# A change to a kernel

A Trainium2 kernel in raw Bass. Each change is traced through the code before it is run; then its result is given, and at the end why.

## The inputs

From the reference program:

~~~python
D_MODEL = 2048
BATCH = 1
SEQ = 256
DEPTH = 1
MIX_WIDTH = D_MODEL
DIFF_WIDTH = MIX_WIDTH // 2
SB_WIDTH = MIX_WIDTH - DIFF_WIDTH
DIFF_HEADS = 4
DIFF_QK_DIM = DIFF_WIDTH // (2 * DIFF_HEADS)
DIFF_V_DIM = 2 * DIFF_QK_DIM
SB_HEADS = 8
SB_HEAD_DIM = SB_WIDTH // SB_HEADS
D_FF = ((8 * D_MODEL // 3 + 255) // 256) * 256
ROPE_THETA = 500000.0
ROPE_DIM = DIFF_QK_DIM // 4
Q_BLOCK = 128
EPS = 1e-5
DIFF_QK_COLS = DIFF_HEADS * DIFF_QK_DIM
DIFF_V_COLS = DIFF_HEADS * DIFF_V_DIM
IN_COLS = 4 * DIFF_QK_COLS + DIFF_V_COLS + 3 * SB_WIDTH
kernel_name = "hybrid_diffattn_stickbreaking_macaron"
_drawn_inputs = setup_inputs
def setup_inputs(seed: int = 0) -> dict:
    key = jax.random.key(seed)
    ks = jax.random.split(key, 24)
    f32 = jnp.float32
    nrm = lambda k, shape, s: jax.random.normal(k, shape, f32) * s
    gain = lambda k, n: 1.0 + 0.01 * jax.random.normal(k, (DEPTH, n), f32)
    return {
        "x": jax.random.normal(ks[0], (BATCH, SEQ, D_MODEL), f32),
        "ffn1_norm": gain(ks[1], D_MODEL),
        "ffn1_w_gate": nrm(ks[2], (DEPTH, D_MODEL, D_FF), D_MODEL ** -0.5),
        "ffn1_w_up": nrm(ks[3], (DEPTH, D_MODEL, D_FF), D_MODEL ** -0.5),
        "ffn1_w_down": nrm(ks[4], (DEPTH, D_FF, D_MODEL), D_FF ** -0.5),
        "mix_norm": gain(ks[5], D_MODEL),
        "w_in": nrm(ks[6], (DEPTH, D_MODEL, IN_COLS), D_MODEL ** -0.5),
        "q_norm": gain(ks[7], DIFF_QK_DIM),
        "k_norm": gain(ks[8], DIFF_QK_DIM),
        "lambda_q1": nrm(ks[9], (DEPTH, DIFF_QK_DIM), 0.1),
        "lambda_k1": nrm(ks[10], (DEPTH, DIFF_QK_DIM), 0.1),
        "lambda_q2": nrm(ks[11], (DEPTH, DIFF_QK_DIM), 0.1),
        "lambda_k2": nrm(ks[12], (DEPTH, DIFF_QK_DIM), 0.1),
        "subln": gain(ks[13], DIFF_V_DIM),
        "w_out": nrm(ks[14], (DEPTH, MIX_WIDTH, D_MODEL), MIX_WIDTH ** -0.5),
        "ffn2_norm": gain(ks[15], D_MODEL),
        "ffn2_w_gate": nrm(ks[16], (DEPTH, D_MODEL, D_FF), D_MODEL ** -0.5),
        "ffn2_w_up": nrm(ks[17], (DEPTH, D_MODEL, D_FF), D_MODEL ** -0.5),
        "ffn2_w_down": nrm(ks[18], (DEPTH, D_FF, D_MODEL), D_FF ** -0.5),
        "final_norm": gain(ks[19], D_MODEL),
    }
def setup_inputs(seed=0):
    import zlib
    import numpy as np
    out = dict(_drawn_inputs(seed))
    spreads = {}
    factors = {'ffn1_norm': 8.0,
     'mix_norm': 5.838,
     'q_norm': 23.653,
     'k_norm': 23.969,
     'lambda_q1': 3.513,
     'subln': 64.0,
     'ffn2_norm': 44.51,
     'final_norm': 33.894,
     'lambda_q2': 6.841,
     'lambda_k2': 3.734}
    for name, (base, spread) in spreads.items():
        noise = np.random.default_rng([zlib.crc32(name.encode()), seed]).standard_normal(out[name].shape)
        drawn = base * np.exp(spread * noise) if base else spread * noise
        out[name] = __import__('jax').numpy.asarray(drawn.astype(out[name].dtype))
    for name, factor in factors.items():
        out[name] = (out[name] * factor).astype(out[name].dtype)
    return out
~~~

## The kernel

This version passes the check below. Parts that the changes do not touch are left out, as marked.

~~~python
from contextlib import ExitStack
import concourse.bass as bass
from concourse import mybir
F32 = mybir.dt.float32
F32R = mybir.dt.float32r
ALU = mybir.AluOpType
ACT = mybir.ActivationFunctionType
AX_X = mybir.AxisListType.X
P = 128
STRIP = 256
EPS = 1e-5
LAMBDA_INIT = 0.2
NEG = -1e30
# ... lines 14 to 19 left out
NORM_MIX, NORM_FFN2, NORM_FINAL = 1, 2, 3
# ... lines 21 to 26 left out
def hybrid_layer(nc, x_t, params, consts, ffn1_gate, ffn1_up, ffn1_down, w_in, w_out,
                 ffn2_gate, ffn2_up, ffn2_down, out_t):
    D = w_out.shape[1]
    FF = ffn1_gate.shape[1]
    T = x_t.shape[2]
# ... lines 32 to 43 left out
    def plan_ffn(gate, up, down, norm_in, norm_out):
        nonlocal s, g, r
        for part, (f0, n) in enumerate(ff_parts):
# ... lines 47 to 50 left out
            phases.append({"kind": "residual", "s0": s, "r0": r, "bodies": NS // 2, "kn": n, "k0": 2 * f0,
                           "w": down, "g0": g - n, "factor": 0.5, "norm": norm_out if last else None})
            s, r = s + NS, r + NS
    plan_ffn(ffn1_gate, ffn1_up, ffn1_down, 0, NORM_MIX)
    phases.append({"kind": "mix", "s0": s, "bodies": 12, "kn": HALF_K})
    s += 24
    phases.append({"kind": "residual", "s0": s, "r0": r, "bodies": NS // 2, "kn": HALF_K, "k0": 0,
                   "w": w_out, "g0": None, "factor": 1.0, "norm": NORM_FFN2})
    s, r = s + NS, r + NS
    plan_ffn(ffn2_gate, ffn2_up, ffn2_down, NORM_FFN2, NORM_FINAL)
    for n, ph in enumerate(phases):
        ph["next_kn"] = phases[n + 1]["kn"] if n + 1 < len(phases) else None
    QK = D // 4
    SBW = D // 2
    mix_strips = []
    for p in range(2):
        for t in range(4):
            mix_strips.append(("diff_qk", 4 * p + t, (t * QK) // STRIP + p))
        for h in range(2):
            mix_strips.append(("diff_v", 2 * p + h, (4 * QK) // STRIP + 2 * p + h))
    sb0 = (4 * QK + SBW) // STRIP
    sb = lambda kind, p: (("sb_v", 4 + p, sb0 + 2 * (SBW // STRIP) + p) if kind == "v" else
                          ("sb_qk", 2 * p + (kind == "k"), sb0 + (kind == "k") * (SBW // STRIP) + p))
# ... lines 74 to 91 stand in the diff
                        for b in banks[step[0]] if any(b in banks[e[0]] for e in order[:n])}
    with ExitStack() as ctx:
        def sbuf(name, shape, dt=F32):
            return ctx.enter_context(nc.sbuf_tensor(name, [P, *shape], dt))
        def sem(name):
            return ctx.enter_context(nc.semaphore(name))
        x_res = sbuf("x_res", [NS, 2, T])
        x_split = sbuf("x_split", [NS, 2, 2, T], F32R)
        h_split = sbuf("h_split", [NS, 2, 2, T], F32R)
        w_raw = sbuf("w_raw", [RAW_SLOTS, K_SLOT * STRIP])
        w_split = sbuf("w_split", [SPLIT_SLOTS, 2, K_SLOT * STRIP], F32R)
        lo_sum = sbuf("lo_sum", [2, 2, T])
        strip_sum = sbuf("strip_sum", [2, 2, T])
# ... lines 105 to 114 stand in the diff
        param_sb = sbuf("param_sb", [param_n])
        const = lambda name: const_sb[:, const_at[name][0]:const_at[name][1]]
        param = lambda name: param_sb[:, param_at[name][0]:param_at[name][1]]
        gain = param("gain").rearrange("p (n k) -> p n k", n=4)
        cos_gain = sbuf("cos_gain", [2, T])
        rot_gain = sbuf("rot_gain", [2, 32])
        subln_gain = sbuf("subln_gain", [2])
        lam_in = sbuf("lam_in", [2])
        lam_exp = sbuf("lam_exp", [2])
        lam_diff = sbuf("lam_diff", [1])
        neg_lam = sbuf("neg_lam", [1])
        warm = sbuf("warm", [1])
        qk = sbuf("qk", [4, 2, T])
        v = sbuf("v", [2, 2, STRIP])
        prob = sbuf("prob", [4, 384])
        prob_t = sbuf("prob_t", [2, 384])
# ... lines 131 to 138 stand in the diff
        inv_sum = sbuf("inv_sum", [4, 3])
        out_sq = prob[:, 0:3, :].rearrange("p a b -> p (a b)")[:, 0:1024].rearrange("p (h d t) -> p h d t", h=2, d=2)
        z = prob[:, 0:2, :]
        softplus = prob[:, 2:4, :]
        sb_weight = prob_t[:, :, :]
        psum = ctx.enter_context(nc.psum_tensor("psum", [P, 8, 512], F32))
# ... lines 145 to 160 left out
        squared = sem("squared")
        x_hi_made = sem("x_hi_made")
        x_ready = sem("x_ready")
# ... lines 164 to 169 stand in the diff
        out_ready = sem("out_ready")
        lam_ones = sem("lam_ones")
        lam_exped = sem("lam_exped")
        mix_scaled = sem("mix_scaled")
        v_ready = sem("v_ready")
        qk_squared = sem("qk_squared")
        qk_cosined = sem("qk_cosined")
        qk_normed = sem("qk_normed")
# ... lines 178 to 184 stand in the diff
        max_step = sem("max_step")
        exped = sem("exped")
        weight_step = sem("weight_step")
        turned = sem("turned")
        turn_copied = sem("turn_copied")
        values_done = sem("values_done")
        out_copied = sem("out_copied")
# ... lines 192 to 198 stand in the diff
        sb_scores_done = sem("sb_scores_done")
        sb_abs = sem("sb_abs")
# ... lines 201 to 213 left out
        lo_value = lambda c: LO_CREDIT + 2 * (c + 1)
        used_value = lambda c: USED_CREDIT + c + 1
# ... lines 216 to 221 stand in the diff
            "sb_sums": lambda n: (sb_expo, 2 * n + 1), "sb_values": lambda n: (sb_ready, n + 1),
        }
# ... lines 224 to 232 left out
        def both(ap):
            return ap.unsqueeze(1).broadcast_to([ap.shape[0], 2, ap.shape[1]])
        def weights_of(ph):
            def rows(w, strip, k0, kn):
                return w.rearrange("(k p) (s n) -> p k s n", p=P, n=STRIP)[:, k0:k0 + kn, strip, :]
# ... lines 238 to 263 left out
        @block.gpsimd
        def _(pool):
# ... lines 266 to 283 stand in the diff
                    pool.wait_ge(qk_ready, n)
                nc.gpsimd.tensor_tensor(roped[:, :, :], strip_sum[:, n % 2, :, :], both(cos_gain[:, (n % 4) // 2, :]),
# ... lines 286 to 295 stand in the diff
            rotary_cos(4)
            qk_power(4)
# ... lines 298 to 302 left out
            norm_rstd(NORM_FFN2)
            norm_rstd(NORM_FINAL)
        @block.scalar
        def _(act):
# ... lines 307 to 309 left out
            def hi_parts(c, turn, slot, kn):
                act.wait_ge(landed[slot], 16 * (turn + 1))
                act.wait_ge(chunk_used, c + 1)
                half = kn * STRIP // 2
                for h in range(2):
                    nc.scalar.activation(w_split[:, slot % 2, 0, h * half:(h + 1) * half],
                                         w_raw[:, slot, h * half:(h + 1) * half], ACT.Copy).then_inc(hi_made, 1)
            def copy_lo(s, j, factor):
                act.wait_ge(chunk_used, used_value(2 * s + 1))
                act.wait_ge(psum_freed, freed_value(s - 1))
                nc.scalar.activation(lo_sum[:, j, :, :], psum[:, 2 * j:2 * j + 2, 256:512], ACT.Copy,
                                     scale=factor).then_inc(lo_copied, 1)
            def square_and_hi(q, strip, j, n, x_wait):
# ... lines 323 to 326 left out
                nc.scalar.activation(squares[:, j, :, :], x_res[:, strip, :, :], ACT.Square).then_inc(squared, 1)
                if n != NORM_FINAL:
                    for b in range(2):
                        ins = nc.scalar.activation(x_split[:, strip, b, 0, :], x_res[:, strip, b, :], ACT.Copy,
                                                   scale=gain_by_strip[:, n, strip, b:b + 1])
                    ins.then_inc(x_hi_made, 1)
# ... lines 333 to 340 left out
            nc.scalar.activation(lam_exp[:, :], psum[:, 4, 0:2], ACT.Exp).then_inc(lam_exped, 1)
            nc.scalar.activation(warm[:, :], param_sb[:, 0:1], ACT.Silu)
            def ffn_in(ph):
                def body(i):
                    s = ph["s0"] + 2 * i
                    g = ph["g0"] + i
                    turn = ph["s0"] // 2 + i
# ... lines 348 to 359 left out
                    nc.scalar.activation(h_split[:, i, :, 0, :], strip_sum[:, 1, :, :], ACT.Copy).then_inc(hidden_hi, 1)
                loop(act, ph["bodies"], body, last=ph["kn"] != ph["next_kn"])
            def residual(ph):
                def body(i):
                    at_end = isinstance(i, int) and i == ph["bodies"] - 1
                    for j in range(2):
                        s = ph["s0"] + 2 * i + j
                        turn = ph["s0"] // 2 + i + j
# ... lines 368 to 378 left out
            def mix(ph):
                after = {cc: [] for cc in range(48)}
# ... lines 381 to 384 left out
                def exps(p):
                    act.wait_ge(max_step, 3 * p + 3)
                    for c in range(4):
                        for b, (lo, hi) in enumerate(((0, 128), (128, 384))):
                            ins = nc.scalar.activation(prob[:, c, lo:hi], prob[:, c, lo:hi], ACT.Exp,
                                                       bias=neg_max[:, c, b:b + 1], accum_out=exp_sum[:, c, b:b + 1])
                    ins.then_inc(exped, 1)
                def turn_copy(p):
                    act.wait_ge(turned, p + 1)
                    nc.scalar.activation(prob_t[:, :, :], psum[:, 4:6, 0:384], ACT.Copy).then_inc(turn_copied, 1)
                def out_copy(p):
                    act.wait_ge(values_done, p + 1)
                    got = psum[:, 6:8, :].rearrange("p h (d t) -> p h d t", d=2)
                    nc.scalar.activation(head_out[:, :, :, :], got, ACT.Copy).then_inc(out_copied, 1)
                    nc.scalar.activation(out_sq, got, ACT.Square).then_inc(out_squared, 1)
                def out_hi_parts(p):
                    act.wait_ge(out_normed, p + 1)
                    for d in range(2):
                        ins = nc.scalar.activation(h_split[:, 2 * p:2 * p + 2, d, 0, :], head_out[:, :, d, :], ACT.Copy,
                                                   scale=subln_gain[:, d:d + 1])
                    ins.then_inc(out_hi, 1)
                def sb_logs(p):
                    act.wait_ge(sb_scores_done, p + 1)
                    got = psum[:, 4:6, 0:384]
                    nc.scalar.activation(softplus, got, ACT.Abs, scale=SCALE).then_inc(sb_abs, 1)
                    nc.scalar.activation(z, got, ACT.Copy, scale=SCALE).then_inc(sb_z, 1)
                    act.wait_ge(sb_abs, p + 1)
                    nc.scalar.activation(softplus, softplus, ACT.Exp, scale=-1.0).then_inc(sb_log, 1)
# ... lines 413 to 417 left out
                def sb_hi_parts(p):
                    act.wait_ge(sb_values_done, p + 1)
                    nc.scalar.activation(h_split[:, 4 + p, :, 0, :], psum[:, 4:6, 0:256], ACT.Copy).then_inc(sb_hi, 1)
                for cc, kind, n in pe_steps:
                    if kind == "scores":
                        after[cc].append((exps, n))
                    if kind == "turn":
# ... lines 425 to 432 stand in the diff
                        after[cc].append((sb_exp, n))
                    if kind == "sb_values":
                        after[cc].append((sb_hi_parts, n))
                for m, (kind, n, _) in enumerate(mix_strips):
                    s = ph["s0"] + m
                    for half in range(2):
                        cc = 2 * m + half
                        if half:
                            if kind in ("diff_qk", "sb_qk"):
                                copy_lo(s, m % 2, 1.0)
# ... lines 443 to 452 stand in the diff
                        if half and kind == "diff_qk":
                            qk_square(n)
                        for task, p in after[cc]:
# ... lines 456 to 459 left out
        def _(dve):
            dve.sem_inc(lo_made, LO_CREDIT)
            dve.sem_inc(psum_freed, FREED_CREDIT)
            stt = nc.vector.scalar_tensor_tensor
# ... lines 464 to 471 left out
            def add_halves(s, j):
                dve.wait_ge(lo_copied, s + 1)
                nc.vector.tensor_tensor(strip_sum[:, j, :, :], psum[:, 2 * j:2 * j + 2, 0:256], lo_sum[:, j, :, :],
                                        ALU.add).then_inc(psum_freed, 1)
                dve.wait_ge(psum_freed, freed_value(s))
            def x_lo_and_sum(q, strip, j, n):
                if n != NORM_FINAL:
                    dve.wait_ge(x_hi_made, q + 1)
                    for b in range(2):
                        ins = stt(x_split[:, strip, b, 1, :], x_res[:, strip, b, :], gain_by_strip[:, n, strip, b:b + 1],
                                  x_split[:, strip, b, 0, :].bitcast(F32), ALU.mult, ALU.subtract)
                    ins.then_inc(x_ready, 1)
                dve.wait_ge(squared, q + 1)
                dve.wait_ge(squares_added, q + n + 1)
                nc.vector.tensor_tensor(square_sum[:, :, :], square_sum[:, :, :], squares[:, j, :, :],
                                        ALU.add).then_inc(squares_added, 1)
            def clear_sum():
# ... lines 489 to 499 stand in the diff
            nc.vector.tensor_tensor(lam_in[:, :], lam[:, :, 0], lam[:, :, 1], ALU.mult).then_inc(lam_ready, 1)
            nc.vector.tensor_scalar(subln_gain[:, :], param("subln"), 1.0 - LAMBDA_INIT, None, ALU.mult)
# ... lines 502 to 508 left out
            for n, name in enumerate(("q_norm", "k_norm")):
                nc.vector.tensor_scalar(cos_gain[:, n, :], const("cos"), param(name), None, ALU.mult)
                nc.vector.tensor_scalar(rot_gain[0:32, n, :], const("rot")[0:32, :], param_sb[0:32, param_at[name][0]:param_at[name][1]],
                                        None, ALU.mult)
# ... lines 513 to 515 left out
            nc.vector.tensor_scalar(neg_lam[:, :], lam_diff[:, :], -LAMBDA_INIT, None, ALU.add).then_inc(prepared, 1)
            def scale_strip(out, j):
                nc.vector.tensor_tensor(out, strip_sum[:, j, :, :], both(rstd[:, :]), ALU.mult).then_inc(scaled, 1)
            def ffn_in(ph):
                def body(i):
                    s = ph["s0"] + 2 * i
                    g = ph["g0"] + i
                    kn = ph["kn"]
                    if ph["entry"] and isinstance(i, int) and i == 0:
# ... lines 525 to 531 stand in the diff
                    lo_parts(2 * s + 4, 0, kn)
                    add_halves(s + 1, 1)
                    scale_strip(strip_sum[:, 1, :, :], 1)
                    dve.wait_ge(silu_done, g + 1)
                    dve.wait_ge(scaled, 2 * g + 2)
                    nc.vector.tensor_tensor(strip_sum[:, 1, :, :], strip_sum[:, 1, :, :], silu_out[:, :, :],
                                            ALU.mult).then_inc(hidden_done, 1)
# ... lines 539 to 542 left out
                loop(dve, ph["bodies"], body, first=ph["entry"], last=ph["kn"] != ph["next_kn"])
            def residual(ph):
                def body(i):
                    at_end = isinstance(i, int) and i == ph["bodies"] - 1
                    for j in range(2):
# ... lines 548 to 554 left out
                        stt(x_res[:, strip, :, :], psum[:, 2 * j:2 * j + 2, 0:256], ph["factor"], x_res[:, strip, :, :],
                            ALU.mult, ALU.add).then_inc(psum_freed, 1)
                        dve.wait_ge(psum_freed, freed_value(s))
                        nc.vector.tensor_tensor(x_res[:, strip, :, :], x_res[:, strip, :, :], lo_sum[:, j, :, :],
                                                ALU.add).then_inc(res_done, 1)
                        if kn is not None:
                            lo_parts(2 * s + 3, b, kn)
                        if ph["norm"] is not None:
                            x_lo_and_sum(8 * ph["norm"] + strip, strip, j, ph["norm"])
                loop(dve, ph["bodies"], body, last=ph["kn"] != ph["next_kn"])
            def mix(ph):
# ... lines 566 to 572 stand in the diff
                    dve.wait_ge(rot_done, n + 1)
# ... lines 574 to 583 stand in the diff
                    mask = const("causal").unsqueeze(1).broadcast_to([P, 4, 384])
                    stt(prob[:, :, :], psum[:, 4:8, 0:384], SCALE, mask, ALU.mult, ALU.add).then_inc(scored, 1)
                    dve.wait_ge(scored, p + 1)
                    nc.vector.tensor_reduce(seg_max[:, :, :], prob[:, :, :].rearrange("p c (g n) -> p c g n", n=P), AX_X,
# ... lines 588 to 592 left out
                    nc.vector.tensor_scalar(neg_max[:, :, :], seg_max[:, :, 0:2], -1.0, None, ALU.mult).then_inc(max_step, 1)
                def weights(p):
# ... lines 595 to 598 left out
                    nc.vector.tensor_scalar(inv_sum[:, 2:4, 0:2], inv_sum[:, 2:4, 0:2], neg_lam[:, 0:1], None,
                                            ALU.mult).then_inc(weight_step, 1)
# ... lines 601 to 603 left out
                    segs = prob[:, :, :].rearrange("p c (g n) -> p (c g) n", n=P)
                    inv = inv_sum[:, :, :].rearrange("p c g -> p (c g)").unsqueeze(2).broadcast_to([P, 12, P])
                    nc.vector.tensor_tensor(segs, segs, inv, ALU.mult).then_inc(weight_step, 1)
                    dve.wait_ge(weight_step, step + 4)
# ... lines 608 to 620 stand in the diff
                    dve.wait_ge(out_hi, p + 1)
                    for d in range(2):
                        ins = stt(h_split[:, 2 * p:2 * p + 2, d, 1, :], head_out[:, :, d, :], subln_gain[:, d:d + 1],
                                  h_split[:, 2 * p:2 * p + 2, d, 0, :].bitcast(F32), ALU.mult, ALU.subtract)
                    ins.then_inc(diff_ready, 1)
                def diagonals(ap):
                    return ap.rearrange("p h (g n) -> p h g n", n=P)[:, :, 0:3:2, :]
                def on_diagonals(name):
                    return const(name).unsqueeze(1).unsqueeze(1).broadcast_to([P, 2, 2, P])
                def sb_softplus(p):
                    dve.wait_ge(sb_log, 2 * p + 2)
                    stt(softplus, z, 0.0, softplus, ALU.max, ALU.add).then_inc(sb_soft, 1)
                    dve.wait_ge(sb_soft, 2 * p + 1)
                    nc.vector.tensor_tensor(diagonals(softplus), diagonals(softplus), on_diagonals("strict"),
                                            ALU.mult).then_inc(sb_soft, 1)
                def sb_exponent(p):
                    dve.wait_ge(sb_sums_done, p + 1)
                    nc.vector.tensor_tensor(sb_weight, z, psum[:, 6:8, 0:384], ALU.subtract).then_inc(sb_expo, 1)
                    dve.wait_ge(sb_expo, 2 * p + 1)
                    nc.vector.tensor_tensor(diagonals(sb_weight), diagonals(sb_weight), on_diagonals("strict_neg"),
                                            ALU.add).then_inc(sb_expo, 1)
                def sb_lo_parts(p):
                    dve.wait_ge(sb_hi, p + 1)
                    nc.vector.tensor_tensor(h_split[:, 4 + p, :, 1, :], psum[:, 4:6, 0:256],
                                            h_split[:, 4 + p, :, 0, :].bitcast(F32), ALU.subtract).then_inc(sb_ready, 1)
                for cc, kind, n in pe_steps:
                    if kind == "norm":
# ... lines 648 to 661 stand in the diff
                        after[cc].append((sb_exponent, n))
                    if kind == "sb_values":
                        after[cc].append((sb_lo_parts, n))
                for m, (kind, n, _) in enumerate(mix_strips):
                    s = ph["s0"] + m
                    j = m % 2
                    for half in range(2):
                        cc = 2 * m + half
                        if half:
# ... lines 671 to 677 stand in the diff
                            else:
# ... lines 679 to 685 stand in the diff
                                ins.then_inc(psum_freed, 1)
                        c = 2 * ph["s0"] + cc + 2
                        lo_parts(c, c % 4, HALF_K)
                        for task, p in after[cc]:
                            task(p)
# ... lines 691 to 697 stand in the diff
                    ins = stt(x_res[:, strip, b, :], x_res[:, strip, b, :], gain_by_strip[:, NORM_FINAL, strip, b:b + 1],
                              rstd[:, :], ALU.mult, ALU.mult)
                if strip % 2:
                    ins.then_inc(out_ready, 1)
        @block.tensor
        def _(pe):
            pe.sem_inc(chunk_used, USED_CREDIT)
            mm = nc.tensor.matmul
            def hi_lo_products(out, first, last, stationary, moving, moving_hi):
                def high():
                    return mm(out, stationary[0], moving, start=first, stop=last)
                def low():
                    return mm(out[:, 256:512], stationary[1], moving_hi, start=False, stop=False)
# ... lines 711 to 715 left out
            def chunk(c, slot, j, kn, second, left, before_last=None, still=False):
                pe.wait_ge(lo_made, lo_value(c))
                w = w_split[:, slot % 2, :, 0:kn * STRIP].rearrange("p l (k n) -> p l k n", n=STRIP)
                for b in range(2):
                    cols = slice(b * P, (b + 1) * P)
                    for k in range(kn):
# ... lines 722 to 726 left out
                        if still:
                            ins = hi_lo_products(psum[:, 2 * j + b, :], first, last,
                                                 (a[:, 0, cols], a[:, 1, cols]), w[:, :, k, :], w[:, 0, k, :])
                        else:
                            ins = hi_lo_products(psum[:, 2 * j + b, :], first, last,
                                                 (w[:, 0, k, cols], w[:, 1, k, cols]), a, a[:, 0, :])
                ins.then_inc(chunk_used, 1)
            def x_block(second):
                return lambda k: x_split[:, (HALF_K * second + k) // 2, k % 2, :, :]
            def wait_banks(kind, n):
                for e in sorted(before[(kind, n)]):
                    pe.wait_ge(*bank_freed[e[0]](e[1]))
# ... lines 739 to 752 stand in the diff
                    s = ph["s0"] + 2 * i
                    pe.wait_ge(psum_freed, s + 1)
                    pe.wait_ge(x_ready, 8 * n + 4)
                    chunk(2 * s, 0, 0, ph["kn"], False, x_block(0))
                    if ph["entry"] and isinstance(i, int) and i == 0:
# ... lines 758 to 763 stand in the diff
                loop(pe, ph["bodies"], body, first=ph["entry"])
            def residual(ph):
# ... lines 766 to 768 left out
                if ph["g0"] is not None:
                    ready = ((hidden_ready, ph["g0"] + kn // 2), (hidden_ready, ph["g0"] + kn))
                else:
                    ready = ((diff_ready, 2), (sb_ready, 4))
                def body(i):
                    for j in range(2):
                        s = ph["s0"] + 2 * i + j
                        pe.wait_ge(psum_freed, s + 1)
                        pe.wait_ge(*ready[0])
# ... lines 778 to 782 left out
                        chunk(2 * s + 1, 2 * j + 1, j, kn, True, h_block(1), before_last=ready[1])
                loop(pe, ph["bodies"], body)
            def qk_norm(n):
# ... lines 786 to 792 stand in the diff
                pe.wait_ge(qk_ready, 4 * p + 4)
                wait_banks("scores", p)
                for c in range(4):
                    q, k = qk[:, c // 2, c % 2, :], qk[:, 2 + c // 2, c % 2, :]
                    mm(psum[:, 4 + c, 0:P], q[:, 0:P], k[:, 0:P], start=True, stop=True)
                    ins = mm(psum[:, 4 + c, P:384], q[:, P:T], k, start=True, stop=True)
                ins.then_inc(scores_done, 1)
            def turn(p):
                pe.wait_ge(weight_step, 5 * p + 5)
                wait_banks("turn", p)
                for h in range(2):
                    for b in range(3):
                        ins = nc.tensor.transpose(psum[:, 4 + h, b * P:(b + 1) * P], prob[:, h, b * P:(b + 1) * P],
                                                  const("ident"))
                ins.then_inc(turned, 1)
            def weighted_values(out, v0, v1, weights):
                mm(out, v0, weights[:, 0:T], start=True, stop=False)
                return mm(out[:, P:T], v1, weights[:, T:384], start=False, stop=True)
            def values(p):
# ... lines 812 to 814 left out
                wait_banks("values", p)
                for h in range(2):
                    for d in range(2):
                        cols = slice(d * P, (d + 1) * P)
                        ins = weighted_values(psum[:, 6 + h, d * T:(d + 1) * T], v[:, 0, h, cols], v[:, 1, h, cols],
                                              prob_t[:, h, :])
                ins.then_inc(values_done, 1)
# ... lines 822 to 830 stand in the diff
                wait_banks("sb_scores", p)
                for h in range(2):
                    q, k = qk[:, 0, h, :], qk[:, 1, h, :]
                    mm(psum[:, 4 + h, 0:T], k[:, 0:P], q, start=True, stop=True)
                    ins = mm(psum[:, 4 + h, T:384], k[:, P:T], q[:, P:T], start=True, stop=True)
                ins.then_inc(sb_scores_done, 1)
            def sb_sums(p):
                pe.wait_ge(sb_soft, 2 * p + 2)
                wait_banks("sb_sums", p)
                for h in range(2):
                    mm(psum[:, 6 + h, 0:384], const("tri"), softplus[:, h, :], start=True, stop=False)
                    ins = mm(psum[:, 6 + h, P:T], const("ones"), softplus[:, h, T:384], start=False, stop=True)
                ins.then_inc(sb_sums_done, 1)
            def sb_values(p):
                pe.wait_ge(sb_weights, p + 1)
                m = next(m for m, e in enumerate(mix_strips) if e[:2] == ("sb_v", 4 + p))
                pe.wait_ge(psum_freed, freed_value(mix_s0 + m))
                wait_banks("sb_values", p)
                for h in range(2):
                    cols = slice(h * P, (h + 1) * P)
# ... lines 851 to 857 stand in the diff
                    s = ph["s0"] + m
                    for half in range(2):
                        if half == 0:
                            pe.wait_ge(psum_freed, s + 1)
                        if m == 0:
                            pe.wait_ge(x_ready, 8 * NORM_MIX + 4 + 4 * half)
                        c = 2 * s + half
                        chunk(c, c % 4, m % 2, HALF_K, half == 1, x_block(half), still=kind in ("diff_v", "sb_v"))
                        for cc, step, n in pe_steps:
                            if cc == 2 * m + half:
                                steps[step](n)
            pe.wait_ge(consts_landed, 16)
            pe.wait_ge(lam_ready, 1)
            mm(psum[:, 4, 0:2], const("ones"), lam_in[:, :], start=True, stop=True).then_inc(lam_ones, 1)
# ... lines 872 to 877 stand in the diff
    c = {"ones": np.ones((P, P)), "ident": np.eye(P), "tri": key[:, None] >= key[None, :]}
    diag = np.where(key[:, None] >= key[None, :], 0.0, NEG)
    c["causal"] = np.concatenate([diag, np.zeros((P, P)), diag], axis=1)
    after = key[None, :] > key[:, None]
    c["strict"] = after
    c["strict_neg"] = np.where(after, 0.0, NEG)
    inv_freq = np.float32(500000.0) ** (-np.arange(0, 32, 2, dtype=np.float32) / np.float32(32))
    ang = (tok.astype(np.float32)[None, :] * inv_freq[:, None]).astype(np.float32)
    c["cos"] = np.concatenate([np.cos(ang), np.cos(ang), np.ones((P - 32, 256))], axis=0)
    c["sin"] = np.concatenate([np.sin(ang), np.sin(ang), np.zeros((P - 32, 256))], axis=0)
    rot = np.zeros((P, 32))
# ... lines 889 to 892 left out
    c["minus_half"] = np.full((P, 1), -0.5)
    return np.ascontiguousarray(np.concatenate([np.asarray(c[n], np.float32) for n in CONST_COLS], axis=1))
def kernel(x, ffn1_norm, ffn1_w_gate, ffn1_w_up, ffn1_w_down, mix_norm, w_in, q_norm, k_norm, lambda_q1, lambda_k1,
# ... lines 896 to 899 left out
    _, tokens, width = x.shape
    blocks = width // P
    x_t = np.ascontiguousarray(np.asarray(x)[0].T.reshape(blocks, P, tokens).transpose(1, 0, 2))
# ... lines 903 to 917 left out
~~~

## The check

Each version is built for the chip and then run in the instruction-level simulator with its race detector on. The run must end, and the outputs must be finite and agree with the reference within bounds. A version can fail by a data race, a semaphore race, a deadlock, NaN or inf, wrong values, a read of memory that it has not written, or a refusal by the build. The simulator fills memory that was never written with NaN and refuses most reads of bytes that still belong to an earlier tile.

## Change 1, to the kernel above

~~~diff
--- before.py
+++ after.py
@@ -74,18 +74,20 @@
     for kind, p in (("q", 0), ("k", 0), ("v", 0), ("q", 1), ("k", 1), ("v", 1),
                     ("q", 2), ("k", 2), ("q", 3), ("k", 3), ("v", 2), ("v", 3)):
         mix_strips.append(sb(kind, p))
-    pe_steps = [(0, "norm", NORM_MIX)]
-    pe_steps += [(2 * m + 2, "qk_norm", n) for n, m in enumerate((0, 1, 2, 3, 6, 7, 8, 9))]
+    pe_steps = [(0, "norm", NORM_MIX), (1, "norm_spread", NORM_MIX)]
+    for n, m in enumerate((0, 1, 2, 3, 6, 7, 8, 9)):
+        pe_steps += [(2 * m + 2, "qk_norm", n), (2 * m + 3, "qk_spread", n)]
     for p in range(2):
         pe_steps += [(12 * p + 10, "scores", p), (12 * p + 13, "turn", p), (12 * p + 14, "values", p),
-                     (12 * p + 15, "out_norm", p)]
+                     (12 * p + 15, "out_norm", p), (12 * p + 16, "out_spread", p)]
     for p, (a, b, c) in enumerate(((28, 30, 32), (34, 36, 38), (40, 42, 46), (44, 46, 47))):
         pe_steps += [(a, "sb_scores", p), (b, "sb_sums", p), (c, "sb_values", p)]
     rank = {"values": 0, "sb_values": 0}
     pe_steps.sort(key=lambda e: (e[0], rank.get(e[1], 1)))
-    banks = {"lambda": "X", "norm": "X", "qk_norm": "X", "scores": "XY", "turn": "X", "values": "Y",
-             "out_norm": "X", "sb_scores": "X", "sb_sums": "Y", "sb_values": "X"}
-    order = [("lambda", 0), ("norm", 0)] + [e[1:] for e in pe_steps] + [("norm", NORM_FFN2), ("norm", NORM_FINAL)]
+    banks = {"lambda": "X", "norm": "X", "norm_spread": "Y", "qk_norm": "X", "qk_spread": "Y", "scores": "XY",
+             "turn": "X", "values": "Y", "out_norm": "X", "out_spread": "Y", "sb_scores": "X", "sb_sums": "Y", "sb_values": "X"}
+    order = [("lambda", 0), ("norm", 0), ("norm_spread", 0)] + [e[1:] for e in pe_steps]
+    order += [(kind, n) for n in (NORM_FFN2, NORM_FINAL) for kind in ("norm", "norm_spread")]
     before = {}
     for n, step in enumerate(order):
         before[step] = {next(e for e in reversed(order[:n]) if b in banks[e[0]])
@@ -105,10 +107,10 @@
         squares = sbuf("squares", [2, 2, T])
         silu_out = sbuf("silu_out", [2, T])
         square_sum = sbuf("square_sum", [2, T])
-        mean_sq = sbuf("mean_sq", [T])
+        mean_sq = sbuf("mean_sq", [4])
+        diag = sbuf("diag", [4, P])
         rstd = sbuf("rstd", [T])
-        mean_sq_tok = sbuf("mean_sq_tok", [4])
-        rstd_tok = sbuf("rstd_tok", [4])
+        rstd_tok = sbuf("rstd_tok", [2])
         const_at, const_n = columns(CONST_COLS)
         param_at, param_n = columns(PARAM_COLS)
         const_sb = sbuf("const_sb", [const_n])
@@ -131,8 +133,8 @@
         head_out = sbuf("head_out", [2, 2, T])
         roped = sbuf("roped", [2, T])
         rot_sin = sbuf("rot_sin", [2, T])
-        qk_mean = sbuf("qk_mean", [2, T])
-        qk_rstd = sbuf("qk_rstd", [2, T])
+        head_mean = sbuf("head_mean", [4])
+        head_rstd = sbuf("head_rstd", [4])
         seg_max = sbuf("seg_max", [4, 3])
         neg_max = sbuf("neg_max", [4, 2])
         exp_sum = sbuf("exp_sum", [4, 2])
@@ -164,6 +166,9 @@
         squares_added = sem("squares_added")
         norm_done = sem("norm_done")
         norm_mean = sem("norm_mean")
+        norm_power = sem("norm_power")
+        norm_diag = sem("norm_diag")
+        norm_spread_done = sem("norm_spread_done")
         norm_ready = sem("norm_ready")
         prepared = sem("prepared")
         lam_ready = sem("lam_ready")
@@ -178,7 +183,9 @@
         qk_mean_done = sem("qk_mean_done")
         rot_done = sem("rot_done")
         qk_roped = sem("qk_roped")
-        qk_rstd_done = sem("qk_rstd_done")
+        qk_power_done = sem("qk_power_done")
+        qk_diag = sem("qk_diag")
+        qk_spread_done = sem("qk_spread_done")
         qk_ready = sem("qk_ready")
         scores_done = sem("scores_done")
         scored = sem("scored")
@@ -192,7 +199,9 @@
         out_squared = sem("out_squared")
         out_summed = sem("out_summed")
         out_mean = sem("out_mean")
-        out_rstd = sem("out_rstd")
+        out_power_done = sem("out_power_done")
+        out_diag = sem("out_diag")
+        out_spread_done = sem("out_spread_done")
         out_normed = sem("out_normed")
         out_hi = sem("out_hi")
         diff_ready = sem("diff_ready")
@@ -216,6 +225,8 @@
         freed_value = lambda s: FREED_CREDIT + s + 1
         bank_freed = {
             "lambda": lambda n: (lam_exped, 1), "norm": lambda n: (norm_mean, n + 1),
+            "norm_spread": lambda n: (norm_ready, n + 1), "qk_spread": lambda n: (qk_ready, n + 1),
+            "out_spread": lambda n: (out_normed, n + 1),
             "qk_norm": lambda n: (rot_done, n + 1), "scores": lambda n: (scored, n + 1),
             "turn": lambda n: (turn_copied, n + 1), "values": lambda n: (out_squared, n + 1),
             "out_norm": lambda n: (out_mean, n + 1), "sb_scores": lambda n: (sb_z, n + 1),
@@ -266,18 +277,14 @@
             pool.dma_start(param_sb[:, :], params).then_inc(params_landed, 16)
             pool.dma_start(const_sb[:, :], consts).then_inc(consts_landed, 16)
             pool.wait_ge(consts_landed, 16)
-            def power(out, in_, shape, done):
-                nc.gpsimd.tensor_tensor(out, in_, const("minus_half").broadcast_to(shape), ALU.pow).then_inc(done, 1)
+            def power(out, in_, done):
+                nc.gpsimd.tensor_tensor(out, in_, const("minus_half").broadcast_to(out.shape), ALU.pow).then_inc(done, 1)
             def norm_rstd(n):
                 pool.wait_ge(norm_mean, n + 1)
-                if n in (NORM_MIX, NORM_FINAL):
-                    nc.gpsimd.tensor_tensor(rstd_tok[:, :], mean_sq_tok[:, :],
-                                            const("minus_half").broadcast_to([P, 4]), ALU.pow)
-                power(rstd[:, :], mean_sq[:, :], [P, T], norm_ready)
+                power(rstd_tok[:, :], mean_sq[:, 0:2], norm_power)
             norm_rstd(0)
             norm_rstd(NORM_MIX)
             pool.wait_ge(prepared, 1)
-            half3 = const("minus_half").unsqueeze(1).broadcast_to([P, 2, T])
             def rotary_cos(n):
                 pool.wait_ge(mix_scaled, n + 1)
                 if n:
@@ -286,10 +293,10 @@
                                         ALU.mult).then_inc(qk_cosined, 1)
             def qk_power(n):
                 pool.wait_ge(qk_mean_done, n + 1)
-                nc.gpsimd.tensor_tensor(qk_rstd[:, :, :], qk_mean[:, :, :], half3, ALU.pow).then_inc(qk_rstd_done, 1)
+                power(head_rstd[:, :], head_mean[:, :], qk_power_done)
             def out_power(p):
                 pool.wait_ge(out_mean, p + 1)
-                nc.gpsimd.tensor_tensor(qk_rstd[:, :, :], qk_mean[:, :, :], half3, ALU.pow).then_inc(out_rstd, 1)
+                power(head_rstd[:, :], head_mean[:, :], out_power_done)
             for n in range(4):
                 rotary_cos(n)
                 qk_power(n)
@@ -425,8 +432,8 @@
                         after[cc].append((turn_copy, n))
                     if kind == "values":
                         after[cc].append((out_copy, n))
-                    if kind == "out_norm":
-                        after[cc + 1].append((out_hi_parts, n))
+                    if kind == "out_spread":
+                        after[cc].append((out_hi_parts, n))
                     if kind == "sb_scores":
                         after[cc].append((sb_logs, n))
                     if kind == "sb_sums":
@@ -443,10 +450,10 @@
                             else:
                                 act.wait_ge(chunk_used, used_value(2 * s + 1))
                                 act.wait_ge(psum_freed, freed_value(s - 1))
-                                act.wait_ge(norm_ready, NORM_MIX + 1)
+                                act.wait_ge(norm_power, NORM_MIX + 1)
                                 for b in range(2):
                                     ins = nc.scalar.activation(lo_sum[:, m % 2, b, :], psum[:, 2 * (m % 2) + b, 256:512],
-                                                               ACT.Copy, scale=rstd_tok[:, 2 * b:2 * b + 1])
+                                                               ACT.Copy, scale=rstd_tok[:, b:b + 1])
                                 ins.then_inc(lo_copied, 1)
                         c = 2 * ph["s0"] + cc + 2
                         hi_parts(c, c // 4, c % 4, HALF_K)
@@ -489,11 +496,18 @@
                 nc.vector.memset(square_sum[:, :, :], 0.0).then_inc(squares_added, 1)
             def norm_means(n):
                 dve.wait_ge(norm_done, n + 1)
-                if n in (NORM_MIX, NORM_FINAL):
-                    nc.vector.tensor_scalar(mean_sq_tok[:, :], psum[:, 5, 0:4], 1.0 / D, EPS, ALU.mult, ALU.add)
-                nc.vector.tensor_scalar(mean_sq[:, :], psum[:, 4, 0:T], 1.0 / D, EPS, ALU.mult, ALU.add).then_inc(norm_mean, 1)
+                nc.vector.tensor_scalar(mean_sq[:, 0:2], psum[:, 4, 0:2], 1.0 / D, EPS, ALU.mult, ALU.add).then_inc(norm_mean, 1)
                 if n != NORM_FINAL:
                     clear_sum()
+                dve.wait_ge(norm_power, n + 1)
+                diagonal(2, rstd_tok[:, :], norm_diag)
+            def diagonal(blocks, values, done):
+                nc.vector.tensor_tensor(diag[:, 0:blocks, :], const("ident").unsqueeze(1).broadcast_to([P, blocks, P]),
+                                        values.unsqueeze(2).broadcast_to([P, blocks, P]), ALU.mult).then_inc(done, 1)
+            def norm_copy(n):
+                dve.wait_ge(norm_spread_done, n + 1)
+                nc.vector.tensor_copy(rstd[:, :], psum[:, 6, 0:T]).then_inc(norm_ready, 1)
+                dve.wait_ge(norm_ready, n + 1)
             clear_sum()
             dve.wait_ge(params_landed, 16)
             lam = param("lambda").rearrange("p (a b) -> p a b", b=2)
@@ -525,7 +539,8 @@
                         norm_means(ph["norm"])
                     lo_parts(2 * s + 2, 2, kn)
                     add_halves(s, 0)
-                    dve.wait_ge(norm_ready, ph["norm"] + 1)
+                    if ph["entry"] and isinstance(i, int) and i == 0:
+                        norm_copy(ph["norm"])
                     scale_strip(strip_sum[:, 0, :, :], 0)
                     lo_parts(2 * s + 3, 3, kn)
                     kn = ph["next_kn"] if isinstance(i, int) and i == ph["bodies"] - 1 else kn
@@ -566,7 +581,7 @@
                 after = {cc: [] for cc in range(50)}
                 def rotary(n):
                     dve.wait_ge(qk_normed, n + 1)
-                    nc.vector.tensor_scalar(qk_mean[:, :, :], psum[:, 4, :].rearrange("p (h t) -> p h t", h=2), 1.0 / P, EPS,
+                    nc.vector.tensor_scalar(head_mean[:, :], psum[:, 4, 0:4], 1.0 / P, EPS,
                                             ALU.mult, ALU.add).then_inc(qk_mean_done, 1)
                     nc.vector.tensor_tensor(rot_sin[0:32, :, :], psum[0:32, 5, :].rearrange("p (h t) -> p h t", h=2),
                                             both(const("sin")[0:32, :]), ALU.mult).then_inc(rot_done, 1)
@@ -574,10 +589,14 @@
                     dve.wait_ge(qk_cosined, n + 1)
                     nc.vector.tensor_tensor(roped[0:32, :, :], roped[0:32, :, :], rot_sin[0:32, :, :],
                                             ALU.add).then_inc(qk_roped, 1)
+                    dve.wait_ge(qk_power_done, n + 1)
+                    diagonal(4, head_rstd[:, :], qk_diag)
+                def spread_rstd():
+                    return psum[:, 6, :].rearrange("p (h t) -> p h t", h=2)
                 def qk_finish(n):
-                    dve.wait_ge(qk_rstd_done, n + 1)
+                    dve.wait_ge(qk_spread_done, n + 1)
                     dve.wait_ge(qk_roped, n + 1)
-                    nc.vector.tensor_tensor(qk[:, n % 4, :, :], roped[:, :, :], qk_rstd[:, :, :],
+                    nc.vector.tensor_tensor(qk[:, n % 4, :, :], roped[:, :, :], spread_rstd(),
                                             ALU.mult).then_inc(qk_ready, 1)
                 def maxima(p):
                     dve.wait_ge(scores_done, p + 1)
@@ -608,13 +627,15 @@
                     nc.vector.tensor_tensor(prob[:, 0:2, :], prob[:, 0:2, :], prob[:, 2:4, :], ALU.add).then_inc(weight_step, 1)
                 def out_means(p):
                     dve.wait_ge(out_summed, p + 1)
-                    nc.vector.tensor_scalar(qk_mean[:, :, :], psum[:, 4:6, 0:T], 1.0 / (2 * P), EPS, ALU.mult,
+                    nc.vector.tensor_scalar(head_mean[:, :], psum[:, 4, 0:4], 1.0 / (2 * P), EPS, ALU.mult,
                                             ALU.add).then_inc(out_mean, 1)
+                    dve.wait_ge(out_power_done, p + 1)
+                    diagonal(4, head_rstd[:, :], out_diag)
                 def out_finish(p):
-                    dve.wait_ge(out_rstd, p + 1)
+                    dve.wait_ge(out_spread_done, p + 1)
                     dve.wait_ge(out_copied, p + 1)
                     for h in range(2):
-                        ins = nc.vector.tensor_tensor(head_out[:, h, :, :], head_out[:, h, :, :], both(qk_rstd[:, h, :]),
+                        ins = nc.vector.tensor_tensor(head_out[:, h, :, :], head_out[:, h, :, :], both(psum[:, 6, h * T:(h + 1) * T]),
                                                       ALU.mult)
                     ins.then_inc(out_normed, 1)
                 def out_lo_parts(p):
@@ -648,14 +669,16 @@
                         after[cc].append((norm_means, n))
                     if kind == "qk_norm":
                         after[cc].append((rotary, n))
-                        after[cc + 1].append((qk_finish, n))
+                    if kind == "qk_spread":
+                        after[cc].append((qk_finish, n))
                     if kind == "scores":
                         after[cc].append((maxima, n))
                         after[cc + 1].append((weights, n))
                     if kind == "out_norm":
                         after[cc].append((out_means, n))
-                        after[cc + 1].append((out_finish, n))
-                        after[cc + 1].append((out_lo_parts, n))
+                    if kind == "out_spread":
+                        after[cc].append((out_finish, n))
+                        after[cc].append((out_lo_parts, n))
                     if kind == "sb_scores":
                         after[cc].append((sb_softplus, n))
                     if kind == "sb_sums":
@@ -671,7 +694,7 @@
                             if kind in ("diff_qk", "sb_qk"):
                                 add_halves(s, j)
                                 if m == 0:
-                                    dve.wait_ge(norm_ready, NORM_MIX + 1)
+                                    norm_copy(NORM_MIX)
                                 out = strip_sum[:, j, :, :] if kind == "diff_qk" else qk[:, n % 2, :, :]
                                 nc.vector.tensor_tensor(out, strip_sum[:, j, :, :], both(rstd[:, :]),
                                                         ALU.mult).then_inc(mix_scaled, 1)
@@ -679,7 +702,7 @@
                                 dve.wait_ge(lo_copied, s + 1)
                                 for b in range(2):
                                     out = v[:, b, n % 2, :] if kind == "diff_v" else v[:, b, 0, :]
-                                    ins = stt(out, psum[:, 2 * j + b, 0:256], rstd_tok[:, 2 * b:2 * b + 1],
+                                    ins = stt(out, psum[:, 2 * j + b, 0:256], rstd_tok[:, b:b + 1],
                                               lo_sum[:, j, b, :], ALU.mult, ALU.add)
                                     if b == 0:
                                         ins.then_inc(v_ready, 1)
@@ -691,7 +714,7 @@
             for ph in phases:
                 {"ffn_in": ffn_in, "residual": residual, "mix": mix}[ph["kind"]](ph)
             norm_means(NORM_FINAL)
-            dve.wait_ge(norm_ready, NORM_FINAL + 1)
+            norm_copy(NORM_FINAL)
             dve.wait_ge(squared, 8 * 4)
             for strip in range(NS):
                 for b in range(2):
@@ -739,14 +762,22 @@
             def norm(n):
                 pe.wait_ge(squares_added, 9 * n + 9)
                 wait_banks("norm", n)
-                for b in range(2):
-                    ins = mm(psum[:, 4, 0:T], const("ones"), square_sum[:, b, :], start=b == 0, stop=b == 1)
-                if n in (NORM_MIX, NORM_FINAL):
-                    for t in range(2):
-                        for b in range(2):
-                            ins = mm(psum[:, 5, 2 * t:2 * t + 2], square_sum[:, b, t * P:(t + 1) * P],
-                                     const("ones")[:, 0:2], start=b == 0, stop=b == 1)
+                for t in range(2):
+                    for b in range(2):
+                        ins = mm(psum[:, 4, t:t + 1], square_sum[:, b, t * P:(t + 1) * P], const("ones")[:, 0:1],
+                                 start=b == 0, stop=b == 1)
                 ins.then_inc(norm_done, 1)
+            def spread(kind, n, blocks, ready, done):
+                pe.wait_ge(ready, n + 1)
+                wait_banks(kind, n)
+                mm(psum[:, 6, 0:blocks * P], const("ones"), diag[:, 0:blocks, :].rearrange("p b t -> p (b t)"),
+                   start=True, stop=True).then_inc(done, 1)
+            def norm_spread(n):
+                spread("norm_spread", n, 2, norm_diag, norm_spread_done)
+            def qk_spread(n):
+                spread("qk_spread", n, 4, qk_diag, qk_spread_done)
+            def out_spread(p):
+                spread("out_spread", p, 4, out_diag, out_spread_done)
             def ffn_in(ph):
                 n = ph["norm"]
                 def body(i):
@@ -758,6 +789,8 @@
                         norm(n)
                     pe.wait_ge(x_ready, 8 * n + 8)
                     chunk(2 * s + 1, 1, 0, ph["kn"], True, x_block(1))
+                    if ph["entry"] and isinstance(i, int) and i == 0:
+                        norm_spread(n)
                     pe.wait_ge(psum_freed, s + 2)
                     chunk(2 * s + 2, 2, 1, ph["kn"], False, x_block(0))
                     chunk(2 * s + 3, 3, 1, ph["kn"], True, x_block(1))
@@ -786,7 +819,9 @@
                 pe.wait_ge(qk_squared, n + 1)
                 wait_banks("qk_norm", n)
                 flat = lambda ap: ap.rearrange("p h t -> p (h t)")
-                mm(psum[:, 4, :], const("ones"), flat(squares[:, n % 2, :, :]), start=True, stop=True)
+                for b in range(4):
+                    mm(psum[:, 4, b:b + 1], squares[:, n % 2, b // 2, (b % 2) * P:(b % 2 + 1) * P], const("ones")[:, 0:1],
+                       start=True, stop=True)
                 mm(psum[0:32, 5, :], rot_gain[0:32, (n % 4) // 2, :], flat(strip_sum[0:32, n % 2, :, :]),
                    start=True, stop=True).then_inc(qk_normed, 1)
             def scores(p):
@@ -822,9 +857,10 @@
             def out_norm(p):
                 pe.wait_ge(out_squared, p + 1)
                 wait_banks("out_norm", p)
-                for h in range(2):
+                for b in range(4):
                     for d in range(2):
-                        ins = mm(psum[:, 4 + h, 0:T], const("ones"), out_sq[:, h, d, :], start=d == 0, stop=d == 1)
+                        ins = mm(psum[:, 4, b:b + 1], out_sq[:, b // 2, d, (b % 2) * P:(b % 2 + 1) * P],
+                                 const("ones")[:, 0:1], start=d == 0, stop=d == 1)
                 ins.then_inc(out_summed, 1)
             def sb_scores(p):
                 pe.wait_ge(mix_scaled, 8 + 2 * p + 2)
@@ -851,7 +887,8 @@
                     ins = weighted_values(psum[:, 4 + h, 0:T], v[:, 0, 0, cols], v[:, 1, 0, cols], sb_weight[:, h, :])
                 ins.then_inc(sb_values_done, 1)
             mix_s0 = next(ph["s0"] for ph in phases if ph["kind"] == "mix")
-            steps = {"norm": norm, "qk_norm": qk_norm, "scores": scores, "turn": turn, "values": values,
+            steps = {"norm": norm, "norm_spread": norm_spread, "qk_norm": qk_norm, "qk_spread": qk_spread,
+                     "out_spread": out_spread, "scores": scores, "turn": turn, "values": values,
                      "out_norm": out_norm, "sb_scores": sb_scores, "sb_sums": sb_sums, "sb_values": sb_values}
             def mix(ph):
                 for m, (kind, _, _) in enumerate(mix_strips):
@@ -872,6 +909,7 @@
             for ph in phases:
                 {"ffn_in": ffn_in, "residual": residual, "mix": mix}[ph["kind"]](ph)
             norm(NORM_FINAL)
+            norm_spread(NORM_FINAL)
 def _constants():
     import numpy as np
     key, tok = np.arange(P), np.arange(256)
~~~

### Trace

1. Diff in order.
- `pe_steps`/`banks`/`order`: three spread steps added, all on group Y (psum bank 6).
- SBUF: `mean_sq` becomes [4]; new `diag` [4, P]; `rstd_tok` [2]; `qk_mean` and `qk_rstd` are replaced by `head_mean` and `head_rstd` [4].
- Semaphores: `norm_power`, `norm_diag`, `norm_spread_done`, and the qk and out equivalents. `bank_freed` gains three entries.
- Pool: `power` works on token columns.
- ScalarE: `out_hi_parts` moves to the spread step; `norm_power` guards `rstd_tok`.
- VectorE: `diagonal` and `norm_copy` added; `rotary` and `out_means` end by writing `diag`; the finish tasks read bank 6.
- TensorE: one-column sums into bank 4, and `spread` multiplies ones by `diag` into bank 6.

2. Arithmetic and shapes. `square_sum[:, b, t*P:(t+1)*P]` as stationary with one ones column gives token sums on partitions in column t. Then ones.T @ diag gives rstd[token] on every partition. Two blocks give 256 columns and four give 512, exactly one 2 KiB bank. In `out_norm` the four column groups run one after another, so a later start clears bits only of closed groups. The Trainium skill's PSUM page says start clears bits and leaves data. The means are right.

3. Operands and space. Pool touches only SBUF. Each VectorE product has at most one PSUM input: `roped` with bank 6, or `head_out` with bank 6. `diagonal` reads `ident` and a [P, blocks] SBUF value. Memory shrinks, because two [2, T] buffers leave and `diag` adds 512 floats. `rstd_tok[:, b:b + 1]` matches the new two-column layout. These hold.

4. Could the norm spread deadlock? In `ffn_in`, TensorE runs chunk 2s, `norm`, chunk 2s+1, `norm_spread`. VectorE runs `norm_means` (waits `norm_done`, then `norm_power`, then increments `norm_diag`), `lo_parts`, `add_halves(s, 0)`, `norm_copy`. Chunk 2s+1 needs no later VectorE work in the printed order. In mix, `norm_means` is in after[0], and `norm_copy(NORM_MIX)` stands in half 1, when TensorE can already reach step 1. `norm_ready` now comes from VectorE, counts 1, 2, 3, 4, and each `norm_copy(n)` awaits n+1. No cycle appears.

5. Bank reuse. Y order around the start: `norm_spread` 0, `norm_spread` 1, `qk_spread` 0 to 3, `scores` 0. `qk_spread` 0 waits `norm_ready` 2, `scores` 0 waits `qk_ready` 4. After mix, `norm_spread` NORM_FFN2 waits the last `sb_sums` (`sb_expo` 7). The PSUM hazards are covered by `before`.

6. `before` covers only banks, so who guards `diag`, `head_mean` and `head_rstd`? Early trips: cc 2 `qk_norm` 0, cc 3 `qk_spread` 0. VectorE at after[2] runs `rotary(0)`, which writes `diag`; at after[3] it runs `qk_finish(0)`, which waits `qk_spread_done` 1. Only then does after[4] run `rotary(1)`, which rewrites `diag`. The spread is finished before the rewrite through that wait, and the same holds for n = 1 to 3.

7. Middle trip, where qk and out interleave. m = 6 and 7 give `qk_norm` 4 at cc 14 and `qk_norm` 5 at cc 16; `qk_spread` 4 is at 15 and 5 at 17. For p = 0, `values` is at 14, `out_norm` at 15, `out_spread` at 16. All but `values` and `sb_values` have rank 1, and the sort is stable, with qk entries added first. Order: `values` 0, `qk_norm` 4, `qk_spread` 4, `out_norm` 0, `qk_norm` 5, `out_spread` 0, `qk_spread` 5.

8. At cc 15 VectorE runs `qk_finish(4)` (waits `qk_spread_done` 5), then `out_means(0)`, whose last line `diagonal(4, head_rstd[:, :], out_diag)` writes `diag`. The earlier reader is finished, so this write is ordered.

9. At cc 16 VectorE's list is `rotary(5)`, `out_finish(0)`, `out_lo_parts(0)`. `rotary(5)` ends with `dve.wait_ge(qk_power_done, n + 1)` and `diagonal(4, head_rstd[:, :], qk_diag)`, rewriting all 512 columns of `diag`. The first wait for `out_spread_done` is in `out_finish(0)`, after it. TensorE at cc 16 issues `qk_norm(5)`, then `out_spread(0)`, which reads `diag[:, 0:4, :]`. Its waits are `out_diag` 1 and, for bank Y, `qk_ready` 5, both met by cc 15 work.

10. Does another chain order that read before the write? `rotary(5)` waits `qk_normed` 6, attached to the matmul just before `out_spread(0)`; this says nothing of the next matmul. `qk_cosined` 6 comes from Pool after `mix_scaled` 6 and `qk_ready` 5. `qk_power_done` 6 comes from Pool after `qk_mean_done` 6, which VectorE raises after `qk_normed`. The chunk-use waits for the next weights reach the chunk of cc 16, which TensorE issues before its steps. None includes completion of `out_spread(0)`. The TensorE read and the VectorE write of `diag` are unordered.

11. Could the left-out Pool lines close it? Pool could relay `out_spread_done` if it waited on it, but the diff adds no such wait; the semaphore is new. The hidden lines cannot name it, because an unchanged line predates it.

12. Other places. p = 1: `out_spread` is at 28 beside `sb_scores` 0, which does not write `diag`, so it is safe. `norm_means(NORM_FFN2)` comes after `out_finish(1)`. `head_mean` is rewritten by `rotary(5)` after `out_power_done` 1 was awaited in `out_means(0)`, so it is ordered.

13. Weighing. No deadlock, illegal operand or wrong layout shows. The exposed fault is `diag` at cc 16: its rewrite by `rotary(5)` has no edge after TensorE's `out_spread(0)`. In timing the matmul may well win, because the rewrite passes through a Pool round trip, but the detector judges order, and the missing edge is there on every schedule. The forecast is a data race on `diag`.

Verdict before the run: it fails with a data race (chance of passing: 6 in 100).

### Result

The version failed with a data race.

~~~text
RaceCondition: Single-core race (core 0)
WRITE(diag) without proper synchronization with prior op READ(diag) which is PE instruction #4845, but this WRITE is only synchronized with PE instructions through #4844.
Prior Instruction I-6734 :  PE Matmult wait:S[qk_ready]>=5 out=[dt.float32@psum_set+3072:[[4096, 128], [1, 512]]] in=[dt.float32@diag_set:[[512, 128], [1, 512]], dt.float32@const_sb_set:[[1569, 128], [1, 128]]] start_tensor_calc=True stop_tensor_calc=True tile_size=(128, 128) tile_position=(0, 0)  update:S[out_spread_done]++1
Current Instruction I-3661 : DVE TensorTensor wait:S[qk_power_done]>=6 out=[dt.float32@diag_set:[[512, 128], [1, 512]]] in=[dt.float32@const_sb_set+128:[[1569, 128], [0, 4], [1, 128]], dt.float32@head_rstd_set:[[4, 128], [1, 4], [0, 128]]] op=AluOpType.mult  update:S[qk_diag]++1
~~~

## Trying a fix

Step 9 found it: the READ(diag), PE #4845, is `out_spread(0)` with `qk_ready` >=5; the WRITE is `rotary(5)`'s `diagonal` with `qk_power_done` >=6, ordered only through #4844. The write needs `out_spread_done` 1; no other printed rewrite precedes its reader's wait.

~~~diff
--- before.py
+++ after.py
@@ -590,4 +590,6 @@
                     nc.vector.tensor_tensor(roped[0:32, :, :], roped[0:32, :, :], rot_sin[0:32, :, :],
                                             ALU.add).then_inc(qk_roped, 1)
+                    if n > 4:
+                        dve.wait_ge(out_spread_done, 1)
                     dve.wait_ge(qk_power_done, n + 1)
                     diagonal(4, head_rstd[:, :], qk_diag)
~~~

The wait puts the completed read of `diag` before the rewrite by `rotary(5)`. TensorE reaches `out_spread(0)` without it: `out_diag` 1 and `qk_ready` 5 come from cc 15, so no cycle forms. The second increment of `out_spread_done` needs `out_diag` 2, raised after the waits of `rotary(5)` to `rotary(7)`, so the semaphore is ordered. The remaining risk is a later fault, or wrong values, that the first message hid. Chance of passing: 87 in 100.

The patched version passed the check.

The passing run bears out the added wait; the patched version was not run on a chip. The patch cures the fault: the write of `diag` now follows a completed read. It gives up overlap in `rotary(5)`, whose `diagonal` must await `out_spread(0)`. For `rotary(6)` and `rotary(7)` the wait repeats what `out_finish(0)` already awaited. The bound `n > 4` is tied to the present `pe_steps` schedule.

## Why change 1 failed

The deciding rule, from the message and the Trainium skill's overview page, is that engines run in parallel and only semaphores order them. Before the change there was no `diag`: Pool wrote `qk_rstd`, VectorE read it, and TensorE did not. `out_finish(0)`, queued from `cc` 15, stood ahead of `rotary(5)` on VectorE. A chip has the same missing edge. Whether the matmul would in practice finish before the Pool round trip ends is not run.

The trace in hindsight. The forecast was right. Steps 7 and 9 decided it, and both hold: the sort order at `cc` 16, then VectorE's list with `rotary(5)` ahead of `out_finish(0)`.

Step 10's claim about the chunk-use waits rests on `USED_CREDIT`, whose value is left out, and step 11 argues about unseen Pool lines. The message settles both for this pair of accesses. The patched version passed, so no deadlock, refused operand or second fault lay behind the race, as steps 3 and 4 expected.

To carry over. When a change gives two interleaved task chains one shared SBUF buffer and its ordering table covers only PSUM banks, list both engines' tasks where the chains meet and check that the reader's completion is awaited before the next write.
